# A change to a kernel

A Trainium2 kernel in Tile. Each change is traced through the code before it is run; then its result is given, and at the end why.

## The inputs

From the reference program:

~~~python
D_MODEL = 1024
BATCH = 1
SEQ = 256
DEPTH = 2
GRID_W = 64
CTX_LEN = 256
HEAD_DIM = 64
ROPE_THETA = 10000.0
RMS_EPS = 1e-6
LN_EPS = 1e-5
NEG_INF = -1e30
Q_BLOCK = 128
MLA_HEADS = 4
MLA_Q_LORA = 256
MLA_KV_LORA = 128
MLA_NOPE = 64
MLA_ROPE = 32
MLA_V = 64
GQA_Q_HEADS = 4
GQA_KV_HEADS = 2
WINDOW = 128
W_BLOCK = 128
S5_CHANNELS = 256
S5_GROUP = 16
S5_GROUPS = S5_CHANNELS // S5_GROUP
S5_STATE = 64
S5_DT_MIN = 1e-3
S5_DT_MAX = 1e-1
GMLP_WIDTH = 256
GMLP_CHUNK = 128
GMLP_GROUPS = 4
GMLP_GROUP_DIM = GMLP_WIDTH // GMLP_GROUPS
N_BRANCH = 4
BRANCH_WIDTH = 256
D_FF = 2816
MACARON_WEIGHT = 0.5
N_MOD = 9
MOD_CTX_LAST = 5
SEG_WIDTHS = (MLA_KV_LORA, MLA_ROPE, GQA_KV_HEADS * HEAD_DIM, GQA_KV_HEADS * HEAD_DIM, S5_CHANNELS, MLA_Q_LORA, GQA_Q_HEADS * HEAD_DIM, 2 * GMLP_WIDTH, N_BRANCH * D_MODEL)
N_CTX_SEGS = 5
kernel_name = 'hybrid_prefix_dit_trunk'
F32 = jnp.float32
_first_inputs = setup_inputs
_narrow_inputs = setup_inputs
~~~

The reference program's inputs, by name, type and shape:

~~~text
x: float32 [1, 256, 1024]
c: float32 [1, 1024]
ctx: float32 [1, 256, 1024]
c_ctx: float32 [1024]
w_ada: float32 [2, 1024, 9216]
b_ada: float32 [2, 9216]
norm_pre: float32 [2, 3, 1024]
norm_post: float32 [2, 3, 1024]
w_ffn_in: float32 [2, 2, 1024, 5632]
w_ffn_out: float32 [2, 2, 2816, 1024]
w_in: float32 [2, 1024, 5792]
mla_q_norm: float32 [2, 256]
mla_w_uq: float32 [2, 256, 384]
mla_kv_norm: float32 [2, 128]
mla_w_ukv: float32 [2, 128, 512]
gqa_sink: float32 [2, 4]
s5_lam_re: float32 [2, 2, 16, 64]
s5_lam_im: float32 [2, 2, 16, 64]
s5_log_dt: float32 [2, 2, 16]
s5_b_re: float32 [2, 2, 16, 64, 16]
s5_b_im: float32 [2, 2, 16, 64, 16]
s5_c_re: float32 [2, 2, 16, 16, 64]
s5_c_im: float32 [2, 2, 16, 16, 64]
s5_d: float32 [2, 256]
s5_w_glu: float32 [2, 256, 512]
s5_b_glu: float32 [2, 512]
gmlp_norm: float32 [2, 256]
gmlp_w_s: float32 [2, 4, 128, 128]
gmlp_b_s: float32 [2, 4, 128]
w_branch: float32 [2, 4, 256, 1024]
w_out: float32 [2, 1024, 1024]
~~~

## The kernel

This version passes the check below. Parts that the changes do not touch are left out, as marked.

~~~python
import math
from contextlib import ExitStack
from itertools import zip_longest
from types import SimpleNamespace
import concourse.bass as bass
from concourse import mybir
F32 = mybir.dt.float32
F32R = mybir.dt.float32r
I32 = mybir.dt.int32
AF = mybir.ActivationFunctionType
OP = mybir.AluOpType
PSUM = bass.MemoryType.PSUM
P = 128
D = 1024
DFF = 2816
# ... lines 16 to 59 left out
    ps = pool.tile(sh, F32, tag="s_ps", name="s_ps")
# ... lines 61 to 98 left out
class _Any:
# ... lines 100 to 109 left out
class Ring:
    def __init__(self, K, tag, raw_elems, sub_elems, nraw, nsub, log):
        self.K, self.tag, self.re, self.se, self.nraw, self.nsub = K, tag, raw_elems, sub_elems, nraw, nsub
        self.raws, self.subs, self.uses = log
        self.at, self.raw_dst, self.slots = {}, {}, []
        self.n_raw = self.n_sub = self.loaded = self.done = 0
        self.tiles, self.parts, self.dst, self.placed = {}, {}, {}, set()
        self.pool = self.eng = None
    def raw(self, view, a, b):
        if self.K.rec:
            self.raws.append((view, a, b))
            self.uses.append(0)
        self.n_raw += 1
        return self.n_raw - 1
    def pump(self):
        nc = self.K.nc
        while self.loaded < len(self.raws):
            t = self.raw_dst.pop(self.loaded, None)
            if t is None:
                if len(self.slots) == self.nraw:
                    if self.uses[self.slots[0]]:
                        break
                    self.slots.pop(0)
                self.slots.append(self.loaded)
                t = self.pool.tile([P, self.re], F32, tag=self.tag + "raw", name=self.tag + "raw", bufs=self.nraw)
            view, a, b = self.raws[self.loaded]
            r = t[:, :a * b].rearrange("p (a b) -> p a b", a=a)
            nc.sync.dma_start(r, view)
            self.tiles[self.loaded], self.at[self.loaded] = r, self.K.clock
            self.loaded += 1
    def tile(self, h):
        if self.K.rec:
            self.uses[h] += 1
            return _Any()
        self.pump()
        return self.tiles[h]
    def used(self, h):
        if not self.K.rec:
            self.uses[h] -= 1
            self.pump()
    def ahead(self, n):
        if self.K.rec:
            return
        K = self.K
        while self.done < len(self.subs):
# ... lines 155 to 161 left out
            self.pump()
            if h >= self.loaded or (self.done > self.n_sub and K.clock < self.at[h] + 5.0):
                break
            r = fn(self.tiles[h])
# ... lines 166 to 172 left out
            if K.hi_eng is None:
                K.nc.scalar.activation(h3, r, AF.Copy)
# ... lines 175 to 180 left out
        self.pump()
# ... lines 182 to 188 left out
    def sub(self, h, fn, a, b, la=None):
        if self.K.rec:
            self.subs.append((h, fn, a, b))
# ... lines 192 to 197 left out
class Task:
    def __init__(self, gen, wake):
        self.gen, self.wake, self.done = gen, wake, False
# ... lines 201 to 205 left out
def add_task(K, gen, delay=0.0):
    t = Task(gen, K.clock + delay)
    K.tasks.append(t)
    return t
# ... lines 210 to 216 left out
def finish(K, t):
    while not t.done:
        t.step(K.clock)
def rstd(K, out, x, n):
    v = K.nc.vector
    sq = K.sm.tile([P, 8], F32, tag="rq", name="rq")[:, :n]
    t = K.sm.tile([P, 8], F32, tag="rt", name="rt")[:, :n]
# ... lines 224 to 228 left out
def mm3(K, out, ahi, alo, bhi, blo, first, last):
    mm = K.nc.tensor.matmul
    mm(out, ahi, bhi, start=first, stop=False)
    mm(out, ahi, blo, start=False, stop=False)
    mm(out, alo, bhi, start=False, stop=last)
def transpose(K, out, x):
    n = x.shape[0]
    K.nc.tensor.transpose(out, x, K.ident[:n, :n])
def mm_tile(K):
    return K.ps_mm.tile([P, 512], F32, tag="mm", name="mm")
def aux_tile(K):
    return K.ps_aux.tile([P, 512], F32, tag="aux", name="aux")
def t2k(K, name="t2k"):
    return K.tp.tile([P, 512], F32, tag="t2k", name=name)
# ... lines 243 to 250 stand in the diff
            l, c, k = self.chunks[self.loaded]
            self.K.nc.sync.dma_start(self.places[self.loaded % len(self.places)],
                                     self.K.w_ada[l, P * k:P * k + 2 * P, D * c:D * c + D].rearrange("(i p) c -> p i c", p=P))
            self.loaded += 1
    def run(self, every, bank=aux_tile):
# ... lines 256 to 263 stand in the diff
        for k in range(0, 8, 2):
            w = self.places[self.n % len(self.places)]
            for i in range(2):
                for b in range(2):
                    o = 64 * i + 32 * b
                    nc.tensor.matmul(ps[o:o + 32, :], self.K.sc[:, k + i, :], w[:, i, 512 * b:512 * b + 512], start=k == 0, stop=k == 6,
                                     tile_position=(0, o))
            self.n += 1
            self.pump()
            yield self.every[self.n % 2]
        ev = t2k(self.K, "ev")
        nc.scalar.activation(ev, ps, AF.Copy)
        return ev
    def norm(self, l, s):
        K, nc, v = self.K, self.K.nc, self.K.nc.vector
        for j in range(2):
            ev = yield from self.sums()
            if j == 0:
                A, B = (K.sm.tile([P, 8, 2], F32, tag=t, name=t, bufs=2) for t in ("mA", "mB"))
            yield 6.5
            pt = self.bank(K)
            for k in range(4):
                transpose(K, pt[:, P * k:P * k + P], ev[:, P * k:P * k + P])
            p5 = pt.rearrange("p (k i b r) -> p k i b r", k=4, i=2, b=2)
            bb = K.bT[:, l, 24 * s + 8 * j:24 * s + 8 * j + 8].rearrange("p (b k) -> p k b", b=2)
            o = (B, A)[j].rearrange("p (b k) s -> p k b s", b=2)
            v.tensor_tensor(out=o, in0=p5[:, :, 0, :, 0:2], in1=bb.unsqueeze(3).to_broadcast([P, 4, 2, 2]), op=OP.add)
# ... lines 291 to 315 stand in the diff
        K.nc.gpsimd.dma_start(G[:, st, :], K.gd[l, s][st:st + 1].rearrange("o q c -> o (q c)").to_broadcast([P, D]))
def square_sum(K, src, acc):
    jk = K.sm.tile([P, 512], F32, tag="jk", name="jk", bufs=1)
    K.nc.scalar.activation(jk[:, :src.shape[-1]], src, AF.Square, scale=1.0 / 32.0, accum_out=acc)
class PreNorm:
    def __init__(self, K, l, s):
        self.K, self.l, self.s = K, l, s
        self.hi = K.hp.tile([P, 8, 512], F32R, tag="hThi", name="hThi")
        self.lo = K.hp.tile([P, 8, 512], F32R, tag="hTlo", name="hTlo")
        self.ss, self.rst, self.xs, self.pts = {}, {}, {}, {}
    def square(self, t, h):
        K = self.K
        st = t // 2
        if st not in self.ss:
            self.ss[st] = K.sm.tile([P, 2, 2], F32, tag="pn_ss", name="pn_ss", bufs=2)
        if not K.rec:
            square_sum(K, K.x[:, t, 512 * h:512 * h + 512], self.ss[st][:, t % 2, h:h + 1])
    def stats(self, st):
        K = self.K
        ss = self.ss[st]
        rs = K.sm.tile([P, 2], F32, tag="pn_rs", name="pn_rs", bufs=2)
        rst = K.sm.tile([P, 2], F32, tag="pn_rst", name="pn_rst", bufs=2)
        K.nc.vector.scalar_tensor_tensor(out=rs, in0=ss[:, :, 0], scalar=RMS_EPS, in1=ss[:, :, 1], op0=OP.add, op1=OP.add)
        rstd(K, rst, rs, 2)
        self.rst[st] = rst
    def scale(self, st, h):
        K = self.K
        for t in range(2):
            xs = t2k(K, "xs")
            K.nc.vector.tensor_scalar(out=xs, in0=K.x[:, 2 * st + t, 512 * h:512 * h + 512], scalar1=self.rst[st][:, t:t + 1],
                                      scalar2=None, op0=OP.mult)
            self.xs[h, t] = xs
    def transpose(self, st, h, bank=aux_tile):
        K = self.K
        pts = [bank(K) for _ in range(2)]
        for b in range(4):
            for t in range(2):
                o = 256 * (b % 2) + P * t
                transpose(K, pts[b // 2][:, o:o + P], self.xs[h, t][:, P * b:P * b + P])
        self.pts[h] = pts
    def modulate(self, st, h, los=None, dve=()):
        K, nc = self.K, self.K.nc
        los = los or (nc.vector, nc.vector)
        A, B = K.AB[self.l, self.s]
        for bp in range(2):
            h32 = t2k(K, "h32")
            b0 = 4 * h + 2 * bp
            for k in range(2):
                o, p = h32[:, 256 * k:256 * k + 256], self.pts[h][bp][:, 256 * k:256 * k + 256]
                a, b = A[:, b0 + k, st:st + 1], B[:, b0 + k, st:st + 1]
                if bp in dve:
                    nc.vector.tensor_scalar(out=o, in0=p, scalar1=a, scalar2=b, op0=OP.mult, op1=OP.add)
                else:
                    nc.scalar.activation(o, p, AF.Identity, scale=a, bias=b)
            hv = h32.rearrange("p (k c) -> p k c", k=2)
            oh = self.hi[:, b0:b0 + 2, 256 * st:256 * st + 256]
            nc.vector.tensor_copy(oh, hv)
            los[bp].tensor_tensor(out=self.lo[:, b0:b0 + 2, 256 * st:256 * st + 256], in0=hv, in1=oh.bitcast(F32), op=OP.subtract)
def natural_out(K, y1, lhi, llo, nk, wview, tiles, G, nxt, hold, free):
    nc = K.nc
    v = nc.vector
    ss = K.sm.tile([P, 4, 2], F32, tag="po_ss", name="po_ss", bufs=1)
    rw = K.sm.tile([P, 8], F32, tag="po_rst", name="po_rst", bufs=1)
# ... lines 379 to 381 left out
    while k < nk:
# ... lines 383 to 398 left out
    def first(t):
        square_sum(K, pss[t], ss[:, t, 1:2])
        z1[t] = t2k(K, "z1")
        v.tensor_tensor(out=z1[t], in0=pss[t], in1=G[:, t // 2, 512:1024], op=OP.mult)
    def update(ts):
        a, n = ts[0], len(ts)
        rs = K.sm.tile([P, 2], F32, tag="po_rs", name="po_rs")[:, :n]
        v.scalar_tensor_tensor(out=rs, in0=ss[:, a:a + n, 0], scalar=RMS_EPS, in1=ss[:, a:a + n, 1], op0=OP.add, op1=OP.add)
        rstd(K, r[:, a:a + n], rs, n)
        for t in ts:
            for h, z in ((1, z1[t]), (0, y1[:, t, :])):
# ... lines 410 to 413 left out
                elif nxt is None:
                    nc.sync.dma_start(K.out[0, P * t:P * t + P, 512 * h:512 * h + 512], xv)
    pn = None
# ... lines 417 to 419 left out
    for h in range(2):
        pss = {t: mm_tile(K) for t in tiles}
        nh = len(hold) if h == 1 and hold and len(tiles) > 2 else min(3 + h * len(hold), n)
        for i in range(n - nh):
            s = piece(i, h, None if h == 1 and hold else min(K.W.nsub - 1, n - 1 - i))
            for t in tiles:
                part(pss[t], s, t)
        if h == 0:
            subs = [piece(i, h, n - 1 - i) for i in range(n - nh, n)]
            for t in tiles:
                for j, s in enumerate(subs):
                    part(pss[t], s, t)
                    if t == tiles[-1]:
                        K.W.ahead(j)
                square_sum(K, pss[t], ss[:, t, 0:1])
                v.tensor_tensor(out=y1[:, t, :], in0=pss[t], in1=G[:, t // 2, 0:512], op=OP.mult)
            nc.scalar.activation(warm, K.ident[:, 0:1], AF.Sqrt)
            continue
        if nxt is not None:
            pn = nxt()
        lo_eng = K.lo_eng
        if len(tiles) == 2:
# ... lines 442 to 444 left out
            for t in tiles:
# ... lines 446 to 449 left out
                first(t)
                update([t])
            if pn is not None:
                pn.stats(0)
                for q in range(2):
                    pn.scale(0, q)
# ... lines 456 to 458 left out
        else:
            subs = []
            for i in range(n - nh, n):
                subs.append(piece(i, h, min(K.W.nsub - 1, n - 1 - i)))
                part(pss[0], subs[-1], 0)
            K.lo_eng = nc.gpsimd
            first(0)
# ... lines 466 to 468 left out
            first(1)
# ... lines 470 to 472 left out
            pn.scale(0, 0)
            pn.scale(0, 1)
# ... lines 475 to 477 left out
            first(2)
# ... lines 479 to 487 left out
            first(3)
            update([3])
            pn.stats(1)
        K.lo_eng, K.hi_eng = lo_eng, None
    return pn
def ctx_norm(K, pn):
    for h in range(2):
        pn.scale(1, h)
        pn.transpose(1, h)
    for h in range(2):
        pn.modulate(1, h, (K.nc.vector, K.nc.gpsimd))
class FfnPools:
    def __init__(self, K, l, f, nt, prep):
        self.es, self.pstack = ExitStack(), ExitStack()
        N = P * nt
        self.gp = self.es.enter_context(K.tc.tile_pool(name=f"fg{l}{f}", bufs=1))
        self.pa = self.es.enter_context(K.tc.tile_pool(name=f"hidA{l}{f}", bufs=1))
        self.hidden = lambda dt: [self.pa.tile([P, 11, N], dt, tag=f"ha{k}", name=f"ha{k}") for k in range(2)]
        self.ptask = None
        if prep:
            pp = self.pstack.enter_context(K.tc.tile_pool(name=f"prep{l}", bufs=1))
# ... lines 509 to 515 stand in the diff
    w_in, w_out = K.w_ffn_in[l, f], K.w_ffn_out[l, f]
    hi, lo = pn.hi, pn.lo
    if pools is None:
        pools = FfnPools(K, l, f, nt, prep)
    gp, ha, ptask, pstack = pools.gp, pools.hidden(F32R), pools.ptask, pools.pstack
# ... lines 521 to 527 stand in the diff
            for b in range(8):
                if b == 4 and half_way is not None:
                    half_way()
                mm3(K, ps[:, c0:c1], whi[:, b, :], wlo[:, b, :], hi[:, b, c0:c1], lo[:, b, c0:c1], b == 0, b == 7)
                if (b == 3 and c1 - c0 == 512) or b == 7:
                    tick(K, 2.6)
        early = []
        n_early = 3 if nt == 4 else 0
        sas = []
        blocks = [(c, part, n) for c in range(11) for part in range(2) for n in range(2)]
        def evacuate(c, part, n, ps):
            if part == 0:
                sa = t2k(K, "sa")
                nc.scalar.activation(sa[:, :N], ps[:, :N], AF.Silu)
                sas.append(sa)
# ... lines 543 to 546 left out
            nc.scalar.activation(hh, g[:, :N], AF.Copy)
            nc.vector.tensor_tensor(out=hid(1, 2 * c + n), in0=g[:, :N], in1=hh.bitcast(F32), op=OP.subtract)
        for i, (c, part, n) in enumerate(blocks):
# ... lines 550 to 555 left out
            if n == 0:
                c0 = part * DFF + 256 * c
                r = K.W.raw(w_in[:, c0:c0 + 256].rearrange("(b p) c -> p b c", p=P), 8, 256)
            sub = K.W.sub(r, lambda x, n=n: x[:, :, P * n:P * n + P], 8, P, la=K.W.nsub - 1 - i if i < n_early else None)
            ps = mm_tile(K)
            if i >= n_early:
                mm_block(ps, sub, 0, N)
                evacuate(c, part, n, ps)
                continue
            mm_block(ps, sub, 0, 256, (lambda: ctx_norm(K, pn)) if i == n_early - 1 else None)
            early.append((ps, sub))
            if i == n_early - 1:
                for j, (ps, sub) in enumerate(early):
                    mm_block(ps, sub, 256, 512)
                    K.W.ahead(j)
                    evacuate(*blocks[j], ps)
        finish(K, ada)
        G = gp.tile([P, 2, 1024], F32, tag="G", name="G")
        load_gate(K, l, s, G)
        y1 = gp.tile([P, 4, 512], F32, tag="y1", name="y1")
        wv = lambda k0, n, h: w_out[P * k0:P * k0 + P * n, 512 * h:512 * h + 512].rearrange("(b p) c -> p b c", p=P)
        return natural_out(K, y1, lambda k: hid(0, k), lambda k: hid(1, k), 22, wv, tiles, G, nxt,
                           [(ha[0][:, 2 * j:2 * j + 2, :], ha[1][:, 2 * j:2 * j + 2, :]) for j in range(5)] if nt == 4 else [], False)
def mix(K, l, pn, last, nxt):
    nc = K.nc
    v = nc.vector
    w_in = K.w_in[l]
    hi, lo = pn.hi, pn.lo
    ntq = 2 if last else 4
    Tq = P * ntq
    es = ExitStack()
    enter = es.enter_context
    mp = enter(K.tc.tile_pool(name=f"mix{l}", bufs=1))
# ... lines 589 to 595 left out
    nc.gpsimd.dma_start(gb, K.gmlp_norm[l:l + 1, :].to_broadcast([P, 256]))
# ... lines 597 to 607 left out
    class Proj:
        def __init__(self, col0, ncol, step, out):
            self.col0, self.ncol, self.step, self.out = col0, ncol, step, out
            self.pss, self.subs = {}, {}
        def piece(self, i, la=None):
            st = self.step
            if i % 2 == 0:
                self.r = K.W.raw(w_in[P * st * i:P * st * (i + 2), self.col0:self.col0 + self.ncol].rearrange("(b p) c -> p b c", p=P), 2 * st, self.ncol)
            q = st * (i % 2)
            self.subs[i] = K.W.sub(self.r, lambda x: x[:, q:q + st, :], st, self.ncol, la=la)
# ... lines 618 to 628 left out
        def run(self, tiles, first=0):
            for i in range(first, 8 // self.step):
                self.piece(i)
                for t in tiles:
                    self.part(t, i)
    stack = ExitStack()
    sp5 = stack.enter_context(K.tc.tile_pool(name=f"s5r{l}", bufs=1))
    un = sp5.tile([P, 4, 256], F32, tag="r_un", name="un")
    A = sp5.tile([64, 8, 256], F32, tag="r_A", name="r_A")
    def u_out(t, p):
        v.tensor_copy(un[:, t, :], p)
        c = 16 * ((t + 2) % 4)
        nc.scalar.dma_start(A[c:c + 16], un[:, t, :])
    pu = Proj(416, 256, 4, u_out)
    pb = Proj(0, 416, 2, lambda t, p: nc.scalar.activation(nB[:, t, :], p, AF.Copy))
# ... lines 644 to 656 left out
    def s5_all():
        out = yield from s5_run(K, l, sp5, A, K.tab[l], K.r8d[l], not last)
        yield from s5_glu(K, l, sp5, *out, Tq, new_branch)
    s5t = add_task(K, s5_all(), 2.0)
    pb.run(range(4), 1)
    Proj(672, 512, 2, lambda t, p: nc.scalar.activation(nC[:, t, :], p, AF.Copy)).run(range(ntq))
    zg = mp.tile([P, ntq, 512], F32, tag="zg", name="zg")
    Proj(1184, 512, 2, lambda t, p: nc.scalar.activation(zg[:, t, :], p, AF.Gelu_apprx_tanh)).run(range(ntq))
# ... lines 665 to 669 left out
    Wb = Ring(K, "b", 512, 512, 4 if last else 2, 2, K.blog[l])
    Wb.pool, Wb.eng = mp2, v
    K.lo_eng = nc.gpsimd
    def branches():
        st, sg = ExitStack(), ExitStack()
        if last:
            p = st.enter_context(K.tc.tile_pool(name=f"mla{l}", bufs=1))
            w = mla_load(K, l, p)
        pg = sg.enter_context(K.tc.tile_pool(name=f"gm{l}", bufs=1))
        yield from gmlp(K, l, pg, w3, gb, bs, zg, ntq, new_branch)
        ready.add(3)
        sg.close()
        if not last:
            p = st.enter_context(K.tc.tile_pool(name=f"mla{l}", bufs=1))
            w = mla_load(K, l, p)
        yield from mla(K, l, p, *w, nB, nC, ntq, new_branch)
        ready.add(0)
        st.close()
        if last:
            mo.extend(merged_parts())
        while 2 not in merged:
            yield 2.6
        st = ExitStack()
        p = st.enter_context(K.tc.tile_pool(name=f"gqa{l}", bufs=1))
        yield from gqa(K, l, p, nB, nC, ntq, new_branch)
        ready.add(1)
        st.close()
    def merged_parts():
        fp = enter(K.tc.tile_pool(name=f"mo{l}", bufs=1))
        return [fp.tile([P, 8, Tq], dt, tag=t, name=t) for t, dt in (("mhi", F32R), ("mlo", F32R)) + ((("gates", F32),) if last else ())]
    mo = []
    bt = add_task(K, branches(), 0.0)
    def gate(i, d, out):
        if d % 2 == 0:
            c0 = 1696 + D * i + 128 * d
            gate.r = K.W.raw(w_in[:, c0:c0 + 256].rearrange("(b p) c -> p b c", p=P), 8, 256)
        whi, wlo = K.W.sub(gate.r, lambda x: x[:, :, P * (d % 2):P * (d % 2) + P], 8, P)
        ps = mm_tile(K)
        for b in range(8):
            mm3(K, ps[:, :Tq], whi[:, b, :], wlo[:, b, :], hi[:, b, :Tq], lo[:, b, :Tq], b == 0, b == 7)
            if b in (3, 7):
                tick(K, 2.6 * Tq / 512)
        nc.scalar.activation(out, ps[:, :Tq], AF.Tanh, scale=0.5)
# ... lines 713 to 725 left out
    def merge(i, first, mh=None, gates=None):
        while i not in ready:
            bt.step(K.clock)
        for d in range(8):
            branch_piece(i, d)
            if gates is None:
                sg = t2k(K, "sg")[:, :Tq]
                gate(i, d, sg)
# ... lines 734 to 737 left out
            if first:
# ... lines 739 to 747 left out
    def parts(d, mhi, mlo):
        m = mrg[:, d, :]
        nc.scalar.activation(mhi[:, d, :], m, AF.Copy, scale=0.5)
# ... lines 751 to 755 left out
    if last:
        for d in range(8):
            gate(1, d, mo[2][:, d, :])
# ... lines 759 to 762 left out
    G = mp.tile([P, ntq // 2, 1024], F32, tag="nC", name="G")
    load_gate(K, l, 1, G, ntq // 2)
    if last:
# ... lines 766 to 768 left out
        whold = tuple(wh.tile([P, 2, 512], F32R, tag=f"h{k}", name="whh") for k in range(2))
    K.lo_eng = v
    merge(1, False, (mhi, mlo), gates[0] if last else None)
# ... lines 772 to 774 left out
    hold = [whold] if last else []
    if not last:
        for j in range(2):
            hold.append(tuple(mp.tile([P, 2, 512], F32R, tag=t, name="wo" + t, bufs=2) for t in ("brhi", "brlo")))
        m4 = mp2.tile([P, 4, 2, 512], F32R, tag="mrg", name="wom")
        hold += [(m4[:, 2 * j], m4[:, 2 * j + 1]) for j in range(2)]
    r = natural_out(K, y1, lambda k: mhi[:, k, :], lambda k: mlo[:, k, :], 8, wv, range(ntq), G, nxt, hold, True)
    es.close()
    return r
class Carve:
    def __init__(self, pool, tags, n):
        self.big = [pool.tile([P, n], F32, tag=t, name="carve") for t in tags]
        self.n, self.at, self.cut = n, [0] * len(tags), {}
    def tile(self, shape, dt, tag, name=None, bufs=1):
        n = math.prod(shape[1:])
        if (tag, n) not in self.cut:
            i = next(i for i, a in enumerate(self.at) if a + n <= self.n)
            self.cut[tag, n] = self.big[i][:, self.at[i]:self.at[i] + n]
            self.at[i] += n
        t = self.cut[tag, n]
        if len(shape) == 3:
            t = t.rearrange("p (a b) -> p a b", a=shape[1])
        elif len(shape) == 4:
            t = t.rearrange("p (a b c) -> p a b c", a=shape[1], b=shape[2])
        return t if dt == F32 else t.bitcast(dt)
def s5_discretize(K, pool, sd):
# ... lines 801 to 810 left out
        for k, src in ((0, K.s5_lam_re), (1, K.s5_lam_im)):
# ... lines 812 to 815 left out
    pt = aux_tile(K)
# ... lines 817 to 835 left out
    for _ in zip_longest(exp_exact(nc, small, fl(mag), fl(arg[:, 0]), 2 * G2), sincos(nc, small, fl(co), fl(si), fl(arg[:, 1]), 2 * G2)):
# ... lines 837 to 900 left out
def s5_prep(K, l, pool, tab, loads=None):
# ... lines 902 to 920 left out
    C = T([P, 2, 16, 16], "p_C")
    v.tensor_copy(C.rearrange("p k g h -> p (k g h)"), pc)
    yield 2.5
    B = T([P, 2, 16, 16], "p_B")
# ... lines 925 to 1001 left out
def s5_run(K, l, pool, A, tab, r8d, need_ctx):
# ... lines 1003 to 1080 left out
        py = aux_tile(K)
# ... lines 1082 to 1091 left out
    for qg in range(4):
        S = chunk_states(qg)
        if prev is not None:
            readout(*prev)
            nxt = qg + 1 if need_ctx else qg + 2
# ... lines 1097 to 1117 left out
def to_branch(K, nat, ntq, hi, lo):
    nc = K.nc
    n = P * ntq
    for k in range(2):
        pt = aux_tile(K)
# ... lines 1123 to 1138 left out
        ps = []
# ... lines 1140 to 1151 left out
def gmlp(K, l, pool, w3, gb, bs, zg, ntq, new_branch):
# ... lines 1153 to 1155 left out
    st = K.sm.tile([P, 4, 6], F32, tag="ln_st", name="ln_st", bufs=1)
# ... lines 1157 to 1169 left out
    pt = aux_tile(K)
# ... lines 1171 to 1187 left out
def attend(K, pool, ntq, order, score, vf, scale, out, mask=None, sink=None):
    nc = K.nc
    v = nc.vector
    sm = K.sm
# ... lines 1192 to 1194 left out
    for i in range(len(units) + 3):
        if 2 <= i < len(units) + 2:
# ... lines 1197 to 1199 left out
            pt = aux_tile(K)
# ... lines 1201 to 1205 left out
        if i >= 3:
            t, h, k = units[i - 3]
            nk = keys(t)
            if k % 2 == 0:
                po[t, k // 2] = aux_tile(K)
# ... lines 1211 to 1216 left out
        if i < len(units):
            t, h, k = units[i]
            nk = keys(t)
            ps = aux_tile(K)
# ... lines 1221 to 1224 left out
            mx = sm.tile([P, 1], F32, tag="at_mx", name="at_mx")
            nm = sm.tile([P, 1], F32, tag="at_nm", name="at_nm")
            den = sm.tile([P, 1], F32, tag="at_dn", name="at_dn")
            rd = sm.tile([P, 1], F32, tag="at_rd", name="at_rd")
            v.tensor_reduce(out=mx, in_=ps[:, :nk], axis=mybir.AxisListType.X, op=OP.max)
            if sink is None:
                v.tensor_scalar(out=nm, in0=mx, scalar1=-scale, scalar2=None, op0=OP.mult)
            else:
                v.tensor_scalar(out=mx, in0=mx, scalar1=scale, scalar2=sink[:, h:h + 1], op0=OP.mult, op1=OP.max)
                v.tensor_scalar(out=nm, in0=mx, scalar1=-1.0, scalar2=None, op0=OP.mult)
            a = pool.tile([P, 512], F32, tag="at_p", name="at_p", bufs=3)
            nc.scalar.activation(a[:, :nk], ps[:, :nk], AF.Exp, scale=scale, bias=nm, accum_out=den)
            if sink is not None:
                ex = sm.tile([P, 1], F32, tag="at_es", name="at_es")
# ... lines 1239 to 1244 left out
def mla_load(K, l, pool):
    T = lambda sh, tag, bufs=1: pool.tile(sh, F32, tag=tag, name=tag, bufs=bufs)
# ... lines 1247 to 1257 left out
def mla(K, l, pool, wkv, wq, gk, rm, nB, nC, ntq, new_branch):
# ... lines 1259 to 1261 left out
    T = lambda sh, tag, bufs=1: pool.tile(sh, F32, tag=tag, name=tag, bufs=bufs)
# ... lines 1263 to 1265 left out
    ss = K.sm.tile([P, 8], F32, tag="ml_ss", name="ml_ss", bufs=1)
    rs = K.sm.tile([P, 8], F32, tag="ml_rs", name="ml_rs", bufs=1)
    n = 4 + ntq
    for t in range(4):
        jk = K.sm.tile([P, 512], F32, tag="jk", name="jk", bufs=1)
        nc.scalar.activation(jk[:, :P], nB[:, t, 0:P], AF.Square, scale=P ** -0.5, accum_out=ss[:, t:t + 1])
    for t in range(ntq):
        jk = K.sm.tile([P, 512], F32, tag="jk", name="jk", bufs=1)
        nc.scalar.activation(jk[:, :256], nC[:, t, 0:256], AF.Square, scale=1.0 / 16.0, accum_out=ss[:, 4 + t:5 + t])
    yield 3.0
    pk = aux_tile(K)
    for t in range(4):
        transpose(K, pk[:96, P * t:P * t + P], nB[:, t, 64:160])
    pks = aux_tile(K)
    for t in range(2):
        nc.tensor.matmul(pks[64:96, P * t:P * t + P], ksw[:, t].rearrange("p a b c -> p (a b c)"), K.ident, start=True, stop=True,
                         tile_position=(0, 64))
# ... lines 1283 to 1293 left out
    v.tensor_tensor(out=KT[64:96, :, 0:256], in0=tr[64:96, 0:1].to_broadcast([32, 4, 256]), in1=tr[64:96, 1:2].to_broadcast([32, 4, 256]), op=OP.add)
    nc.scalar.activation(KT[64:96, :, 256:512], pk[64:96, None, 256:512].to_broadcast([32, 4, 256]), AF.Copy)
# ... lines 1296 to 1302 left out
    pt = aux_tile(K)
    for t in range(4):
        transpose(K, pt[:, P * t:P * t + P], nB[:, t, 0:P])
    v.tensor_scalar(out=kvT, in0=pt, scalar1=gk[:, 0:1], scalar2=None, op0=OP.mult)
    qlT = [T([P, 512], "at_p", 3) for _ in range(2)]
    for k in range(2):
        pt = aux_tile(K)
        for t in range(ntq):
            transpose(K, pt[:, P * t:P * t + P], nC[:, t, P * k:P * k + P])
        nc.scalar.activation(qlT[k][:, :Tq], pt[:, :Tq], AF.Copy, scale=gk[:, 1 + k:2 + k])
    yield 2.0
    wk3 = wkv.rearrange("p (h c) -> p h c", h=4)
    for hp in range(2):
        pn = aux_tile(K)
        for e in range(2):
            nc.tensor.matmul(pn[64 * e:64 * e + 64, :], wk3[:, 2 * hp + e, 0:64], kvT, start=True, stop=True, tile_position=(0, 64 * e))
        nc.scalar.activation(KT[0:64, 2 * hp, :], pn[0:64, :], AF.Copy)
# ... lines 1320 to 1322 left out
    for tp in range(2):
        pv = aux_tile(K)
# ... lines 1325 to 1327 left out
        nc.scalar.activation(V[:, 2 * tp:2 * tp + 2].rearrange("p t h c -> p (t h c)"), pv, AF.Copy)
    yield 1.0
    for hp in range(2):
        pn = aux_tile(K)
        for k in range(2):
            for e in range(2):
                nc.tensor.matmul(pn[64 * e:64 * e + 64, :Tq], wq[:, k, 2 * hp + e, 0:64], qlT[k][:, :Tq], start=k == 0, stop=k == 1,
                                 tile_position=(0, 64 * e))
        nc.scalar.activation(QT[0:64, 2 * hp, :], pn[0:64, :Tq], AF.Copy)
        v.tensor_copy(QT[0:64, 2 * hp + 1, :], pn[64:128, :Tq])
    yield 1.0
    pe = aux_tile(K)
    pes = aux_tile(K)
    for k in range(2):
        for h in range(4):
            nc.tensor.matmul(pe[32 * h:32 * h + 32, :Tq], wq[:, k, h, 64:96], qlT[k][:, :Tq], start=k == 0, stop=k == 1,
                             tile_position=(0, 32 * h))
    for k in range(2):
        for h in range(4):
            nc.tensor.matmul(pes[32 * h:32 * h + 32, :256], wqs[:, k, h].rearrange("p a b c -> p (a b c)"), qlT[k][:, :256],
                             start=k == 0, stop=k == 1, tile_position=(0, 32 * h))
# ... lines 1349 to 1351 left out
    for h in range(4):
        v.tensor_tensor(out=QT[64:96, h, 0:256], in0=tq[32 * h:32 * h + 32, 0], in1=tq[32 * h:32 * h + 32, 1], op=OP.add)
        if ntq > 2:
            nc.scalar.activation(QT[64:96, h, 256:512], pe[32 * h:32 * h + 32, 256:512], AF.Copy)
# ... lines 1356 to 1359 left out
    yield from attend(K, pool, ntq, (0, 1, 2, 3), score, lambda t, h, kb: V[:, (0 if t < 2 else 2) + kb, h, :], 96.0 ** -0.5,
# ... lines 1361 to 1364 left out
    K.nc.vector.tensor_tensor(out=lo[:, pair, P * t:P * t + P], in0=p, in1=o.bitcast(F32), op=OP.subtract)
def gqa(K, l, pool, nB, nC, ntq, new_branch):
    nc = K.nc
    v = nc.vector
    T = lambda sh, tag, bufs=1: pool.tile(sh, F32, tag=tag, name=tag, bufs=bufs)
# ... lines 1370 to 1375 left out
    dq.dma_start(sk, K.gqa_sink[l:l + 1, :].to_broadcast([P, 4]))
    yield 2.0
    for src, n in ((nC[:, 0:2, 256:512], 256), (nB[:, 0:2, 160:288], P)):
        tm = T([P, 2, 256], "g_tm")
        for t in range(2):
            sx = src[:, t].rearrange("p (a b c) -> p a b c", b=2, c=16)
# ... lines 1382 to 1385 left out
        v.tensor_tensor(out=src, in0=src, in1=rg[:, :, 0, :n], op=OP.mult)
        v.tensor_tensor(out=src, in0=src, in1=tm[:, :, :n], op=OP.add)
# ... lines 1388 to 1393 left out
    pk = aux_tile(K)
# ... lines 1395 to 1399 left out
    for g in range(2):
        pq = aux_tile(K)
        for t in range(ntq):
            transpose(K, pq[:, P * t:P * t + P], gqs[:, t, P * g:P * g + P])
        nc.scalar.activation(gqT[:, g, :], pq[:, :P * ntq], AF.Copy)
    yield 1.5
    hi, lo = new_branch(1)
    def score(t, h, ps):
        rows = slice(64 * (h // 2), 64 * (h // 2) + 64)
        nc.tensor.matmul(ps, gqT[rows, h % 2, P * t:P * t + P], gkT[rows, (0 if t < 2 else 256):512], start=True, stop=True)
# ... lines 1410 to 1412 left out
    yield from attend(K, pool, ntq, (0, 1, 2, 3), score, vf, 0.125, lambda t, pair, p: put_branch(K, hi, lo, t, pair, p), mk, sk)
_PARAMS = ['x', 'c', 'ctx', 'c_ctx', 'w_ada', 'b_ada', 'norm_pre', 'norm_post', 'w_ffn_in', 'w_ffn_out', 'w_in',
# ... lines 1415 to 1417 left out
_CONSTS = ['ident', 'masks', 'rope_g', 'rope_m']
def trace(K, nc, tc, rec):
    K.nc, K.tc, K.rec = nc, tc, rec
    K.AB, K.gd, K.tab, K.r8d = {}, {}, {}, {}
    K.clock, K.tasks = 0.0, []
    K.lo_eng, K.hi_eng = nc.vector, None
    with ExitStack() as es:
# ... lines 1425 to 1427 left out
        K.W = Ring(K, "w", 2048, 1024, 2, 3, K.wlog)
        K.W.pool = pool("w", 2)
        K.hp = pool("h", 1)
        K.tp = pool("t2k", 5)
        K.sm = pool("sm", 2)
        K.ps_mm = pool("psm", 4, space=PSUM)
        K.ps_aux = pool("psa", 4, space=PSUM)
        K.dr = pool("dr", 1, space=bass.MemoryType.DRAM)
        K.sd = K.dr.tile([P, 32, 32], F32, tag="sd", name="sd")
        for l in range(2):
            K.tab[l] = K.dr.tile([P, 16, 768], F32, tag=f"tab{l}", name=f"tab{l}")
            K.r8d[l] = K.dr.tile([P, 16], F32, tag=f"r8d{l}", name=f"r8d{l}")
# ... lines 1440 to 1446 stand in the diff
        nc.scalar.dma_start(K.ident, K.ident_d)
        rows = t2k(K, "rows")
        nc.scalar.dma_start(rows[0:8, 0:P], K.c_in[0].rearrange("(b p) -> b p", p=P))
        nc.scalar.dma_start(rows[8:16, 0:P], K.cc_in.rearrange("(b p) -> b p", p=P))
        nc.scalar.dma_start(rows[0:48, P:2 * P], K.norm_pre.rearrange("l s (b p) -> (l s b) p", p=P))
        nc.scalar.dma_start(rows[0:72, 2 * P:3 * P], K.b_ada[0].rearrange("(b p) -> b p", p=P))
        nc.scalar.dma_start(rows[0:72, 3 * P:4 * P], K.b_ada[1].rearrange("(b p) -> b p", p=P))
        nc.scalar.dma_start(K.x[:, 0:2, :], K.x_in[0].rearrange("(t p) d -> p t d", p=P))
        pt = aux_tile(K)
# ... lines 1456 to 1464 stand in the diff
        transpose(K, pt[:, 120:192], rows[0:72, 3 * P:4 * P])
        nc.vector.tensor_copy(K.npT.rearrange("p l s b -> p (l s b)"), pt[:, 0:48])
        nc.vector.tensor_copy(K.bT.rearrange("p l b -> p (l b)"), pt[:, 48:192])
        for l in range(2):
            b3 = K.bT[:, l].rearrange("p (s j b) -> p s j b", s=3, j=3)[:, :, 1]
            nc.vector.tensor_scalar(out=b3, in0=b3, scalar1=1.0, scalar2=None, op0=OP.add)
        pn = PreNorm(K, 0, 0)
# ... lines 1472 to 1478 stand in the diff
                    for h in range(2):
                        pn.square(t, h)
                pn.stats(0)
                for h in range(2):
                    pn.scale(0, h)
            if i == 2:
                for h in range(2):
                    pn.transpose(0, h, mm_tile if h else aux_tile)
            for _ in range((1, 1, 1, 1, 2, 2, 0, 0, 0)[min(i, 8)]):
                pools.ptask.step(0.0)
        K.W.ahead(0)
        nc.sync.dma_start(K.x[:, 2:4, :], K.ctx_in[0].rearrange("(t p) d -> p t d", p=P))
        pools.loads.append(s5_load(K, 0, pools.prep, nc.sync, nc.sync))
        K.clock = 5.0
        for h in range(2):
            pn.modulate(0, h, (nc.gpsimd, nc.vector), (1,))
            K.W.ahead(1 + h)
        for t in range(2, 4):
            for h in range(2):
                pn.square(t, h)
        pn.stats(1)
# ... lines 1500 to 1516 stand in the diff
    for n, a in zip(_PARAMS + _CONSTS, args[:-1]):
        setattr(K, ren.get(n, n), a)
    K.out = args[-1]
    K.wlog, K.blog = ([], [], []), {l: ([], [], []) for l in range(2)}
    trace(K, _Any(), _Any(), True)
    trace(K, tc.nc, tc, False)
def _rope(dim, copies):
    import numpy as np
    half = dim // 2
    inv = (np.float32(10000.0) ** (-np.arange(0, half, 2, dtype=np.float32) / np.float32(half))).astype(np.float32)
    pos = np.arange(256)
    row, col = (pos // 64).astype(np.float32), (pos % 64).astype(np.float32)
    cs, sn = [], []
    for p in (row, col):
        a = (p[:, None] * inv[None, :]).astype(np.float32).astype(np.float64)
        cs += [np.cos(a), np.cos(a)]
        sn += [-np.sin(a), np.sin(a)]
    cs, sn = np.concatenate(cs, 1), np.concatenate(sn, 1)
    return np.stack([np.tile(cs, (1, copies)), np.tile(sn, (1, copies))], 0).astype(np.float32)
def _consts():
    import numpy as np
    k = np.arange(128)
    m = np.zeros((128, 2, 128), np.float32)
    m[:, 0, :] = np.where(k[None, :] <= k[:, None], 0.0, -1e30)
    m[:, 1, :] = np.where(k[None, :] >= k[:, None], 0.0, -1e30)
    g = _rope(64, 4).reshape(2, 2, 128, 256).transpose(2, 1, 0, 3)
    r = _rope(32, 4).transpose(2, 0, 1)
    return {'ident': np.eye(128, dtype=np.float32), 'masks': m,
            'rope_g': np.ascontiguousarray(g), 'rope_m': np.ascontiguousarray(r)}
_INS = _PARAMS + _CONSTS
_OUTS = [((1, 256, 1024), 'float32')]
def kernel(**inputs):
# ... lines 1549 to 1551 left out
    from concourse import mybir as _mybir
    from concourse.bass_utils import run_bass_kernel_spmd as _run
# ... lines 1554 to 1556 left out
    for name in _INS:
        a = _np.ascontiguousarray(inputs[name])
        arrays[f"in_{name}_dram"] = a
        args.append(nc.dram_tensor(f"in_{name}_dram", a.shape, _mybir.dt.from_np(a.dtype), kind="ExternalInput").ap())
    for i, (shape, dtype) in enumerate(_OUTS):
        dt = _mybir.dt.from_np(_np.dtype(dtype))
        args.append(nc.dram_tensor(f"out_{i}_dram", shape, dt, kind="ExternalOutput").ap())
# ... lines 1564 to 1567 left out
~~~

## The check

Each version is built for the chip and then run in the instruction-level simulator with its race detector on. The run must end, and the outputs must be finite and agree with the reference within bounds. A version can fail by a data race, a semaphore race, a deadlock, NaN or inf, wrong values, a read of memory that it has not written, or a refusal by the build. The simulator fills memory that was never written with NaN and refuses most reads of bytes that still belong to an earlier tile. Tile gives a tile its slot at its first write; tiles of one tag take their slots in the order in which the code first writes them, while other ready work may be reordered; a deadlock over slots is found when the kernel is built.

## Change 1, to the kernel above

~~~diff
--- before.py
+++ after.py
@@ -243,8 +243,7 @@
 class Ada:
     def __init__(self, K, places, jobs):
         self.K, self.places, self.jobs = K, places, jobs
-        self.chunks = [(l, c, k) for l, s, kind, _ in jobs
-                       for c in ((3 * s, 3 * s + 1) if kind == "norm" else (3 * s + 2,)) for k in range(0, 8, 2)]
+        self.chunks = [(l, c, k) for l, s in jobs for c in (3 * s, 3 * s + 1) for k in range(0, 8, 2)]
         self.loaded = self.n = 0
     def pump(self):
         while self.loaded < min(self.n + len(self.places), len(self.chunks)):
@@ -256,8 +255,8 @@
         self.every, self.bank = every, bank
         self.pump()
         yield every[0]
-        for l, s, kind, weight in self.jobs:
-            yield from (self.norm(l, s) if kind == "norm" else self.gate(l, s, weight))
+        for l, s in self.jobs:
+            yield from self.norm(l, s)
     def sums(self):
         nc = self.K.nc
         ps = self.bank(self.K)
@@ -291,25 +290,91 @@
             v.tensor_tensor(out=o, in0=p5[:, :, 1, :, 0:2], in1=o, op=OP.add)
         v.tensor_tensor(out=A, in0=A, in1=K.npT[:, l, s, :].unsqueeze(2).to_broadcast([P, 8, 2]), op=OP.mult)
         K.AB[l, s] = (A, B)
-    def gate(self, l, s, weight):
-        K, nc, v, q = self.K, self.K.nc, self.K.nc.vector, self.K.nc.gpsimd
+class AdaSum:
+    def __init__(self, K, places, acc, jobs):
+        self.K, self.places, self.acc, self.jobs = K, places, acc, jobs
+        self.chunks = [(l, 3 * s + ("shift", "scale", "gate").index(kind), k, b) for l, s, kind, *_ in jobs for k in range(8) for b in range(2)]
+        self.loaded = self.n = 0
+    def pump(self):
+        while self.loaded < min(self.n + len(self.places), len(self.chunks)):
+            l, c, k, b = self.chunks[self.loaded]
+            c0 = D * c + 512 * b
+            self.K.nc.sync.dma_start(self.places[self.loaded % len(self.places)], self.K.w_ada[l, P * k:P * k + P, c0:c0 + 512])
+            self.loaded += 1
+    def run(self, every):
+        nc = self.K.nc
+        self.pump()
+        yield 6.0
+        for l, s, kind, weight, ns in self.jobs:
+            for k in range(8):
+                for b in range(2):
+                    w = self.places[self.n % len(self.places)]
+                    a = [self.acc[:, st, 512 * b:512 * b + 512] for st in range(2)]
+                    f = [self.K.sc[:, k, st:st + 1] for st in range(2)]
+                    if k == 0:
+                        nc.vector.tensor_scalar(out=a[0], in0=w, scalar1=f[0], scalar2=None, op0=OP.mult)
+                    else:
+                        nc.vector.scalar_tensor_tensor(out=a[0], in0=w, scalar=f[0], in1=a[0], op0=OP.mult, op1=OP.add)
+                    if ns > 1:
+                        nc.scalar.activation(w if k else a[1], w, AF.Copy, scale=f[1])
+                        if k:
+                            nc.gpsimd.tensor_tensor(out=a[1], in0=a[1], in1=w, op=OP.add)
+                    self.n += 1
+                    self.pump()
+                    if k == 7 and b == 1 and kind == "gate":
+                        rows = self.rows(l, s, ns)
+                    yield every
+            yield 2.5
+            if kind == "gate":
+                yield from self.gate(l, s, weight, ns, *rows)
+            else:
+                yield from self.norm(l, s, kind, ns)
+    def total(self, ns):
+        ps = aux_tile(self.K)
+        for st in range(ns):
+            for b in range(2):
+                o = 64 * st + 32 * b
+                self.K.nc.tensor.matmul(ps[o:o + 32, :], self.K.ones[:, 0:32], self.acc[:, st, 512 * b:512 * b + 512], start=True, stop=True,
+                                        tile_position=(0, o))
+        return ps
+    def norm(self, l, s, kind, ns):
+        K, nc, v = self.K, self.K.nc, self.K.nc.vector
+        j = 0 if kind == "shift" else 1
+        ps = self.total(ns)
+        ev = t2k(K, "ev")
+        nc.scalar.activation(ev[:64 * ns], ps[:64 * ns], AF.Copy)
+        if j == 0:
+            K.AB[l, s] = tuple(K.sm.tile([P, 8, 2], F32, tag=t, name=t, bufs=2) for t in ("mA", "mB"))
+        A, B = K.AB[l, s]
+        yield 2.5
+        pt = aux_tile(K)
+        for k in range(4):
+            transpose(K, pt[:, P * k:P * k + 64 * ns], ev[:64 * ns, P * k:P * k + P])
+        p5 = pt.rearrange("p (k s b r) -> p k b s r", k=4, s=2, b=2)[:, :, :, 0:ns, 0]
+        bb = K.bT[:, l, 24 * s + 8 * j:24 * s + 8 * j + 8].rearrange("p (b k) -> p k b", b=2)
+        o = (B, A)[j].rearrange("p (b k) s -> p k b s", b=2)[:, :, :, 0:ns]
+        v.tensor_tensor(out=o, in0=p5, in1=bb.unsqueeze(3).to_broadcast([P, 4, 2, ns]), op=OP.add)
+        if j:
+            v.tensor_tensor(out=A[:, :, 0:ns], in0=A[:, :, 0:ns], in1=K.npT[:, l, s, :].unsqueeze(2).to_broadcast([P, 8, ns]), op=OP.mult)
+    def rows(self, l, s, ns):
+        K = self.K
         c0 = (3 * s + 2) * D
-        ev = yield from self.sums()
-        bp = t2k(K, "bp")
-        v.memset(bp, 0.0)
-        for st in range(2):
-            nc.sync.dma_start(bp[st:st + 97:32, 0:256], K.b_ada[l, c0:c0 + D].rearrange("(q c) -> q c", q=4))
-            nc.sync.dma_start(bp[st:st + 97:32, 256:512], K.norm_post[l, s].rearrange("(q c) -> q c", q=4))
-        yield 8.0
-        pt = self.bank(K)
-        for k in range(4):
-            nc.tensor.matmul(pt[32 * k:32 * k + 32, 0:256], K.sel[:, k // 2, :], ev[:, 256 * (k % 2):256 * (k % 2) + 256], start=True, stop=True,
-                             tile_position=(0, 32 * k))
-        v.tensor_tensor(out=ev[:, :256], in0=pt[:, :256], in1=bp[:, 0:256], op=OP.add)
-        v.scalar_tensor_tensor(out=ev[:, :256], in0=ev[:, :256], scalar=weight, in1=bp[:, 256:512], op0=OP.mult, op1=OP.mult)
-        gd = K.dr.tile([2, 4, 256], F32, tag=f"gd{l}{s}", name=f"gd{l}{s}")
-        for st in range(2):
-            q.dma_start(gd[st], ev[st:st + 97:32, :256])
+        ba, np_ = t2k(K, "ba"), t2k(K, "np")
+        for t, src in ((ba, K.b_ada[l, c0:c0 + D]), (np_, K.norm_post[l, s])):
+            K.nc.gpsimd.memset(t, 0.0)
+            for st in range(ns):
+                K.nc.sync.dma_start(t[64 * st:64 * st + 33:32, :], src.rearrange("(b c) -> b c", b=2))
+        return ba, np_
+    def gate(self, l, s, weight, ns, ba, np_):
+        K, v, q = self.K, self.K.nc.vector, self.K.nc.gpsimd
+        ps = self.total(ns)
+        yield 1.5
+        n = 64 * ns
+        v.tensor_tensor(out=ba[:n], in0=ps[:n], in1=ba[:n], op=OP.add)
+        v.scalar_tensor_tensor(out=ba[:n], in0=ba[:n], scalar=weight, in1=np_[:n], op0=OP.mult, op1=OP.mult)
+        gd = K.dr.tile([2, 2, 512], F32, tag=f"gd{l}{s}", name=f"gd{l}{s}")
+        for st in range(ns):
+            q.dma_start(gd[st], ba[64 * st:64 * st + 33:32, :])
         K.gd[l, s] = gd
 def load_gate(K, l, s, G, ns=2):
     for st in range(ns):
@@ -509,7 +574,7 @@
             self.loads = []
             self.prep = pp
             self.ptask = add_task(K, s5_prep(K, l, pp, K.tab[l], self.loads))
-def ffn(K, l, s, f, pn, tiles, nxt, jobs, every=(5.0, 7.6), pools=None, prep=False):
+def ffn(K, l, s, f, pn, tiles, nxt, jobs, every=1.6, pools=None, prep=False, first=()):
     nc = K.nc
     nt = len(tiles)
     N = P * nt
@@ -521,7 +586,11 @@
     with pools.es as es:
         hb = None
         big = [gp.tile([P, 2, 1024], F32, tag=t, name="ada" + t) for t in ("G", "y1")]
-        ada = add_task(K, Ada(K, big, jobs).run(every), 5.0)
+        def modulation():
+            if first:
+                yield from Ada(K, big, first).run((5.0, 7.6))
+            yield from AdaSum(K, [big[0][:, j // 2, 512 * (j % 2):512 * (j % 2) + 512] for j in range(4)], big[1], jobs).run(every)
+        ada = add_task(K, modulation(), 5.0)
         hid = lambda k, n: (ha[k][:, n, :] if n < 11 else hb[k][:, n - 11, :])
         def mm_block(ps, sub, c0, c1, half_way=None):
             whi, wlo = sub
@@ -1440,7 +1509,7 @@
         C = lambda sh, n: cp.tile(sh, F32, tag=n, name=n)
         K.ident = C([P, P], "ident")
         K.sc = C([P, 8, 32], "sc")
-        K.sel = C([P, 2, 32], "sel")
+        K.ones = C([P, 64], "ones")
         K.npT = C([P, 2, 3, 8], "npT")
         K.bT = C([P, 2, 72], "bT")
         K.x = C([P, 4, 1024], "x")
@@ -1456,9 +1525,7 @@
         transpose(K, pt[:, 0:16], rows[0:16, 0:P])
         nc.vector.memset(K.sc, 0.0)
         nc.scalar.activation(K.sc[:, :, 0:2], pt[:, 0:16].rearrange("p (s b) -> p b s", s=2), AF.Silu)
-        nc.vector.memset(K.sel, 0.0)
-        id4 = K.ident.rearrange("p (a b r) -> p a b r", a=2, b=2)
-        nc.vector.tensor_tensor(out=K.sel[:, :, 0:2], in0=id4[:, 0, :, 0:2], in1=id4[:, 1, :, 0:2], op=OP.add)
+        nc.vector.memset(K.ones, 1.0)
         pt = aux_tile(K)
         transpose(K, pt[:, 0:48], rows[0:48, P:2 * P])
         transpose(K, pt[:, 48:120], rows[0:72, 2 * P:3 * P])
@@ -1472,7 +1539,7 @@
         pools = FfnPools(K, 0, 0, 4, True)
         K.tasks.clear()
         ada = Ada(K, [h[:, 4 * j:4 * j + 4, :].rearrange("p (i a) b -> p i (a b)", i=2) for h in pools.hidden(F32) for j in range(2)],
-                  [(0, 0, "norm", None)])
+                  [(0, 0)])
         for i, _ in enumerate(ada.run((0.0, 0.0), mm_tile)):
             if i == 0:
                 for t in range(2):
@@ -1500,17 +1567,21 @@
         K.tasks.append(pools.ptask)
         for l in range(2):
             last = l == 1
-            jobs = [(0, 0, "gate", 0.5), (0, 1, "norm", None), (0, 1, "gate", 1.0)] if l == 0 else []
-            jobs.append((l, 2, "norm", None))
+            norm = lambda a, b, ns: [(a, b, "shift", None, ns), (a, b, "scale", None, ns)]
             if last:
-                jobs.append((l, 2, "gate", 0.5))
-            pn = ffn(K, l, 0, 0, pn, range(4), lambda: PreNorm(K, l, 1), jobs, (7.6, 7.6) if last else (5.0, 7.6), pools, True)
+                jobs, first, every = [*norm(1, 2, 1), (1, 2, "gate", 0.5, 1)], (), 3.2
+            else:
+                jobs, first, every = [(0, 0, "gate", 0.5, 2), (0, 1, "gate", 1.0, 2), *norm(0, 2, 2)], ((0, 1),), 1.6
+            pn = ffn(K, l, 0, 0, pn, range(4), lambda: PreNorm(K, l, 1), jobs, every, pools, True, first)
             pools = None
             pn = mix(K, l, pn, last, lambda: PreNorm(K, l, 2))
             if last:
                 ffn(K, l, 2, 1, pn, range(2), None, [])
             else:
-                pn = ffn(K, l, 2, 1, pn, range(4), lambda: PreNorm(K, l + 1, 0), [(l, 2, "gate", 0.5)] + [(l + 1, i, *j) for i, w in ((0, 0.5), (1, 1.0)) for j in (("norm", None), ("gate", w))])
+                jobs = [(l, 2, "gate", 0.5, 2)]
+                for i, w in ((0, 0.5), (1, 1.0)):
+                    jobs += [*norm(l + 1, i, 2), (l + 1, i, "gate", w, 2 - i)]
+                pn = ffn(K, l, 2, 1, pn, range(4), lambda: PreNorm(K, l + 1, 0), jobs)
 def trunk(tc, *args):
     K = SimpleNamespace()
     ren = {'x': 'x_in', 'c': 'c_in', 'ctx': 'ctx_in', 'c_ctx': 'cc_in', 'ident': 'ident_d'}
~~~

### Trace

1. Hunks in order.
   - `Ada.chunks` / `run`: jobs become `(l, s)` pairs, norm only.
   - The old `gate` goes (with `K.sel`, `bp`, and `gd` of [2,4,256]). The new `AdaSum` touches four [P,512] places, `acc` [P,2,1024], PSUM tag "aux", t2k tiles ev/ba/np, sm tags mA/mB, and DRAM `gd{l}{s}` of [2,2,512].
   - `ffn` gains `first`. The places become quarters of tag "G", and the accumulator is tag "y1".
   - `K.sel` [P,2,32] becomes `K.ones` [P,64], and its fill becomes a memset.
   - The start-up `Ada` gets `[(0, 0)]`.
   - The layer loop has new job lists with a per-job stream count `ns`, which is 1 in some jobs.

2. Ada with pairs. For `(0, 0)` the chunks are c = 0,1 with k = 0,2,4,6, so 8 loads; `norm` calls `sums` twice with 4 places each, also 8. In the first ffn, `Ada(K, big, first)` uses two [P,2,1024] places, as the `(i p) c -> p i c` load needs. The counts agree.

3. AdaSum loads. One job gives 8 × 2 = 16 chunks, and the run loop consumes 16. First trip: n = 0, pump loads 0..3, and `w = places[0]`. After n = 1, pump loads chunk 4 into `places[0]`. Can that DMA overwrite w too early? The VectorE multiply, the ScalarE in-place scale and the GpSimd add into `a[1]` were all issued earlier in the code on the same tile. Tile tracks the write-after-read over tile accesses and orders the load after them. Middle trip n = 9 uses `places[1]`, holding chunk 9. Last trip n = 15 is k = 7, b = 1. With several jobs chunk order and job order match, since both walk the same list.

4. Arithmetic. At k = 0, `a[0] = w * f[0]` and ScalarE writes `a[1] = w * f[1]`. Later k add `w*f`: VectorE fused for stream 0, ScalarE then GpSimd for stream 1. Partition p then holds the sum over k of row 128k+p. `total` multiplies by `K.ones[:, 0:32]`, all 1.0, contracting 128 partitions: out is 32 equal rows at o = 64·st + 32·b, with column tile o. The outputs sit in disjoint 32-partition quadrants, each with `start=True`; the Trainium skill's PSUM page clears written bits per bank and quadrant, so one group does not disturb another. GpSimd only sees SBUF operands.

5. Norm layout. Transpose of `ev[:64*ns, 128k:128k+128]` lands at columns 128k to 128k+64·ns. `p5` picks column 128k + 64s + 32b. With ns = 1 this reads 128k and 128k+32, both inside the 64 written. The value is model index 512b + 128k + p, block 4b + k, matching `"p (b k) s -> p k b s"` and `bb`. Shift goes to B with bias offset 0, scale to A with offset 8. The mapping holds.

6. Does ns = 1 leave unwritten A/B columns that something reads? Only `norm(1,2,1)` does this. Its PreNorm is created by the last `mix`, where `natural_out` runs on `range(ntq)` with ntq = 2, and `ffn` calls `ctx_norm` only when `n_early` is 3, that is nt = 4. `modulate` reads `A[:, b0 + k, st:st + 1]`, with st = 0 here. Column 1 goes unread as far as the printed lines show.

7. Slots. mA/mB have two buffers, in the order (0,0), (0,1), (0,2), (1,0), (1,1), (1,2). (0,2) needs (0,0)'s slot. The last readers of (0,0) are in `ctx_norm` at block i = 2, and (0,2) comes after two gate jobs of 16 steps. (1,1) needs (0,2)'s slot, freed by `ctx_norm` of ffn (0,2), and comes after a gate, two norm jobs and a gate. t2k has 5 slots: `ba` and `np` live about 4 clock units beside at most two `sa`, and `ctx_norm`'s four `xs` occur near clock 7, before the first `rows` call. No cycle shows.

8. Gate rows. `ba` and `np` are memset whole, then DMAs write partitions 64·st and 64·st+32 with [2,512] rows. `gate` reads `[:64*ns]` of ps, ba and np, all written. `gd[st]` takes partitions 64·st and 64·st+32, i.e. halves b = 0 and 1. `load_gate`'s `"o q c -> o (q c)"` gives 1024 in the correct order.

9. Who fills `gd[1]` when ns = 1? The line is `for st in range(ns): q.dma_start(gd[st], ...)`, so only `gd[0]`, 1024 of 2048 floats, is written. Two gates have ns = 1: (1,1), from `(l + 1, i, "gate", w, 2 - i)` with i = 1, and (1,2), from `(1, 2, "gate", 0.5, 1)`.
   - (1,1): the last mix calls `load_gate(K, l, 1, G, ntq // 2)` with ntq = 2, so ns = 1. Only `gd[0]` is read.
   - (1,2): read by the final `ffn(K, l, 2, 1, pn, range(2), None, [])`. Inside, the unchanged line is `load_gate(K, l, s, G)`, with no count, and the signature is `def load_gate(K, l, s, G, ns=2)`. It loops st = 0, 1 regardless of nt = 2. At st = 1 it issues `gpsimd.dma_start(G[:, 1, :], K.gd[1, 2][1:2]...)`.

10. Is there another writer of `gd12` row 1? The tile is made in `gate` under the tag `gd12`, used once. The removed gate wrote both rows with `for st in range(2)`; the new one does not. Therefore the DMA reads 4 KiB of DRAM that nothing wrote, on every schedule. Row 1 of `gd12` then holds NaN fill. `natural_out` uses `G[:, t // 2, ...]` with t = 0, 1, so only `G[:, 0]`, and the output values would not be touched; but the read itself happens and the check counts it.

11. Remaining: `K.ones` keeps the size of `sel`, 64 floats. The empty job list of the last ffn gives no chunks, and the generator simply ends. PSUM use is one "aux" tile at a time per step. Other uses of `K.sel` in left-out lines cannot be seen.

12. Weighing: the arithmetic, layouts, places and slots of the new scheme hold. One fault is certain on every schedule: the final ffn's default two-stream `load_gate` reads row 1 of `gd12`, which the ns = 1 gate no longer writes. The forecast is a failure by a read of never-written memory; NaN reported in transit would be its nearest alternative.

Verdict before the run: it reads memory that it has not written, or goes out of bounds (chance of passing: 10 in 100).

### Result

The version produced NaN or inf.

~~~text
NonfiniteError: gd12_12377 has 131072 nan elements, 100%
~~~

## Trying a fix

Steps 9 and 10 found this: gd12 is the gate tile for layer 1, s = 2, and 131072 is 128 × 1024, the broadcast row 1, entirely NaN. `ffn` must pass its own stream count, as `mix` does; filling row 1 would only compute an unused gate.

~~~diff
--- before.py
+++ after.py
@@ -641,5 +641,5 @@
         finish(K, ada)
         G = gp.tile([P, 2, 1024], F32, tag="G", name="G")
-        load_gate(K, l, s, G)
+        load_gate(K, l, s, G, nt // 2)
         y1 = gp.tile([P, 4, 512], F32, tag="y1", name="y1")
         wv = lambda k0, n, h: w_out[P * k0:P * k0 + P * n, 512 * h:512 * h + 512].rearrange("(b p) c -> p b c", p=P)
~~~

With two tiles `nt // 2` is 1, so the final `ffn` loads only row 0, which the gate wrote, and `natural_out` reads only `G[:, 0]`. With four tiles the count stays 2, and the gates of (0, 0), (0, 2) and (1, 0) fill both rows. No space or slot changes. The remaining risk is a fault in the last, short stretch after this load, or wrong values seen only at the end, which is small. Chance of passing: 93 in 100.

The patched version passed the check.

The run confirms that the last load was the whole fault as far as the check sees; the patched version was not run on a chip. The patch cures it: the final `ffn` no longer issues the load of the unwritten row, and the four-tile calls still load both. No overlap and no part of the change is given up. The code shows no other caller to mend, since `mix` already passes `ntq // 2`.

## Why change 1 failed

The deciding rule is the check's own: memory that was never written holds NaN, and a DMA that reads it fails the version even when nothing uses the result. Before the change the old `gate` wrote `gd[st]` with `for st in range(2)`, so the default count of `load_gate` was safe for every tile.

On a chip, by the printed code, stale bytes would land in `G[:, 1]`, while `natural_out` with `range(2)` uses index 0 alone.

The trace in hindsight. The cause was found, but the stated outcome was not the reported one. Steps 9 and 10 decided it and hold. Step 12 forecast "a failure by a read of never-written memory"; the run reported NaN in that read's source view, which the step gave as its nearest alternative.

Some details of the trace are off, without effect on its conclusions. Step 3 names an in-place ScalarE scale and a GpSimd add on the first trip, but at k = 0 ScalarE writes `a[1]` directly and the add is skipped, as step 4 says. Step 7 has `ba` and `np` live about 4 clock units, but `rows` is called before `yield every`, so the printed yields add up to 1.6 + 2.5 + 1.5 = 5.6, or 7.2 where `every` is 3.2. Step 7's "near clock 7" for `ctx_norm` does not follow from the printed calls either: in the first `ffn` two calls of `tick(K, 2.6)` come between `K.clock = 5.0` and it, which gives 10.2 if `tick` adds its argument to the clock. That is still before the first `rows` call, since the task is added with a delay of 5.0 and `Ada.run` then yields 5.0 before any work.

Step 7 leaned on the unprinted `tick` and `step` for its clock values, and step 11 left uses of `K.sel` in unseen lines open. The patched version, with the same jobs and slots, passed, which settles the slots and `K.sel` for the simulator, though not the clock values.

To carry over. When a change makes a producer write fewer rows for some jobs, check every consumer of that tile for a read that still covers all rows, by a default count or otherwise, even where the extra result is never used.
